# A change to a kernel

A Trainium2 kernel in raw Bass. Each change is traced through the code before it is run; then its result is given, and at the end why.

## The inputs

From the reference program:

~~~python
D_MODEL = 1024
BATCH = 1
SEQ = 256
DEPTH = 2
DN_HEADS = 8
DN_DK = 128
DN_DV = 128
DN_CONV = 4
DN_CHUNK = 64
SB_HEADS = 8
SB_DH = 64
SB_BLOCK = 128
D_FF = 3584
N_EXPERTS = 8
TOP_K = 2
MOE_BLOCK = 128
EPS = 1e-6
N_DENSE = (DEPTH + 1) // 2
N_MOE = DEPTH // 2
N_BRANCH = 2
DN_QK = DN_HEADS * DN_DK
DN_V = DN_HEADS * DN_DV
SB_W = SB_HEADS * SB_DH
_WIDTHS = (2 * DN_QK + DN_V, DN_V, DN_HEADS, DN_HEADS, SB_W, SB_W, SB_W, N_BRANCH * D_MODEL)
IN_COLS = sum(_WIDTHS)
SPLIT_AT = tuple(int(s) for s in np.cumsum(_WIDTHS)[:-1])
N_A_LAYERS = DEPTH // 2
N_B_LAYERS = DEPTH - N_A_LAYERS
D_FF_2 = 2816
RMS_EPS = 1e-6
S5_GROUP_CH = 16
S5_GROUPS = D_MODEL // S5_GROUP_CH
S5_STATE = 64
DT_MIN = 0.001
DT_MAX = 0.1
N_HEADS = 16
HEAD_DIM = D_MODEL // N_HEADS
N_KV_HEADS = 4
Q_PER_KV = N_HEADS // N_KV_HEADS
CMP_LEN = 32
CMP_STRIDE = 16
CMP_HIDDEN = 2 * HEAD_DIM
SEL_LEN = 64
SEL_TOPN = 8
WIN = 512
WIN_QB = 128
SEL_QB = 64
N_BRANCH_2 = 3
ATTN_SCALE = HEAD_DIM ** -0.5
def setup_inputs(seed=0):
    out = dict(first_inputs(seed))
    for name, value in second_inputs(seed + 1).items():
        if name != "x":
            out[name + "_2"] = value
    return out
def setup_inputs(seed=0):
    import zlib
    import numpy as np
    out = dict(_drawn_inputs(seed))
    spreads = {}
    factors = {'dn_out_norm': 4.417,
     'router_b': 4.964,
     'ffn1_norm_2': 4.886,
     'mix_norm_2': 6.028,
     'ffn2_norm_2': 5.365,
     's5_a_re_2': 64.0,
     's5_a_im_2': 2.705,
     's5_log_dt_2': 2.775,
     's5_b_re_2': 3.764,
     's5_b_im_2': 3.806,
     's5_c_re_2': 3.769,
     's5_c_im_2': 3.762,
     'kv_norm_2': 8.0,
     'k_norm_cmp_2': 36.566,
     'k_norm_slc_2': 8.0,
     'k_norm_win_2': 8.0,
     'cmp_pos_k_2': 8.0,
     'q_norm_2': 8.0,
     'cmp_pos_v_2': 8.0}
    for name, (base, spread) in spreads.items():
        noise = np.random.default_rng([zlib.crc32(name.encode()), seed]).standard_normal(out[name].shape)
        drawn = base * np.exp(spread * noise) if base else spread * noise
        out[name] = __import__('jax').numpy.asarray(drawn.astype(out[name].dtype))
    for name, factor in factors.items():
        out[name] = (out[name] * factor).astype(out[name].dtype)
    return out
~~~

## The kernel

This version passes the check below. Parts that the changes do not touch are left out, as marked.

~~~python
from contextlib import ExitStack
import concourse.bass as bass
from concourse import mybir
import numpy as np
F32 = mybir.dt.float32
U32 = mybir.dt.uint32
F32R = mybir.dt.float32r
ALU = mybir.AluOpType
ACT = mybir.ActivationFunctionType
AX = mybir.AxisListType.X
P = 128
TOK = 256
NT = TOK // P
D = 1024
KT = D // P
# ... lines 16 to 20 left out
BLK1 = FF1 // 256
BLK2 = FF2 // 256
# ... lines 23 to 28 left out
RING = 6
UNIT = 2048
TWO_PI = 2 * np.pi
def columns(spec):
    at, out = 0, {}
# ... lines 34 to 48 left out
FIRST = 8
UN = columns([("ada0", FIRST), ("w_in0", 30), ("up0", 6), ("w_out0", 4), ("ffn", 3 * BLK1),
              ("w_in1", 30), ("up1", 6), ("w_out1", 4), ("moe", 3 * BLK1 * EXPERTS),
              ("ffn1_0", 3 * BLK2), ("glu", 4), ("ffn2_0", 3 * BLK2), ("kv", 6), ("ffn1_1", 3 * BLK2),
              ("q", 4), ("w_o", 4), ("ffn2_1", 3 * BLK2)])
# ... lines 54 to 60 stand in the diff
FINAL_NORM = 4
def program(nc, A):
    ctx = ExitStack()
    with ctx:
        def sb(name, cols, dt=F32):
            return ctx.enter_context(nc.sbuf_tensor(name, [P, cols], dt))
        sems = {}
        def sem(name):
            if name not in sems:
                sems[name] = ctx.enter_context(nc.semaphore(name))
            return sems[name]
        ATTENTION = dict(attn_vector=("bias_tab", "cmp_src", "kv_sq", "hid_t", "kv_copied", "kc_sq", "kv_ms", "kc_ms", "kv_read",
# ... lines 73 to 80 left out
        def mixer(name, l):
            for group, names in MIXER.items():
                if name in names:
                    return sem(group), l * len(names) + names.index(name) + 1
        def at(name, count, stage=0, total=None):
            return sem(name), stage * (TOTAL[name] if total is None else total) + count
        with ExitStack() as plain:
            ring = [plain.enter_context(nc.sbuf_tensor(f"ring{r}", [P, UNIT], F32)) for r in range(RING)]
        ring_low = [sb(f"ring_low{r}", UNIT, F32R) for r in range(RING)]
# ... lines 90 to 92 left out
        WORK = 28160
        HB, FSB, FGB = WORK, WORK + 2048, WORK + 3072
        with nc.sbuf_tensor("before_gathered", [P, 8192], F32), nc.sbuf_tensor("gathered", [P, 8192], F32) as GATHERED:
            pass
        with nc.sbuf_tensor("big", [P, WORK], F32) as BIG, nc.sbuf_tensor("tail", [P, 4096], F32) as TAIL:
            pass
        PARTS = sb("parts", WORK, F32R)
        TAIL_PARTS = sb("tail_parts", 4096, F32R)
        H = TAIL[:, 0:KT * TOK]
# ... lines 102 to 111 left out
        PS = ctx.enter_context(nc.psum_tensor("banks", [P, 8 * 512], F32))
        bank = [PS[:, b * 512:(b + 1) * 512] for b in range(8)]
# ... lines 114 to 127 left out
        PROJ, CONV, SC = 0, 15360, 21504
        Z_, SBQ, SBK, SBV, GATES = 24 * TOK, 32 * TOK, 36 * TOK, 40 * TOK, 44 * TOK
        SLOT = dict(A=0, B=2048, C=4096, D=SC, E=SC + 2048, F=SC + 4096)
        SQ0 = HB
        EG, WT, ST = FSB, FGB, HB
        LTS, UBUF = HB, SLOT["D"]
        OD, OSB = SLOT["E"], SLOT["F"]
        ZB, VT = CONV + 2048, HB + 1024
        SP = (FSB, CONV + 5120, SBQ, SBQ + 768)
# ... lines 137 to 149 left out
        QB, OB, LG, PT, CPT = 0, 2048, 4096, 10240, HB
# ... lines 151 to 161 left out
        def big(off, width, p0=0, pn=P):
            if off >= WORK:
                return TAIL[p0:p0 + pn, off - WORK:off - WORK + width]
            return BIG[p0:p0 + pn, off:off + width]
        def parts(off, width):
# ... lines 167 to 177 stand in the diff
        NORM_BANK = (7, 7, 0, 7, 7, 7, 0, 4, 0, None, 0, 7)
        ROOM2 = dict(ffn1_0=ROOM_S5, ffn2_0=ROOM_GLU, ffn1_1=ROOM_KV)
# ... lines 180 to 190 stand in the diff
        def turned(area, b):
            return parts(area + b % 2 * 512 + TOK, TOK)
        MOE = UN["moe"]
        XHL = ((22528, 23552), (26624, WORK))
        XSLOT = (XW, XW + UNIT, XW + 2 * UNIT, SEL)
# ... lines 196 to 203 left out
        def loop_rounds(blocks):
            return (blocks - 3) // 2
        tab_dram = A["tab"]
        MIX_UNITS = 12
        WEIGH_OPS = 9
# ... lines 209 to 233 left out
        def _(sp):
# ... lines 235 to 242 left out
            for n in range(RING, 2 * RING):
                sp.wait_ge(sem("unit_done"), n - RING + 1)
# ... lines 245 to 250 left out
            with sp.Fori(2, whole) as m:
                for r in range(RING):
                    sp.wait_ge(sem("unit_done"), m * RING + (r + 1 - RING))
                    sp.dma_start(ring[r][:, :], A["wall"][m * RING + (r + LATER)]).then_inc(sem(f"loaded{r}"), 16)
            for n in range(whole * RING, MOE):
                sp.wait_ge(sem("unit_done"), n - RING + 1)
                sp.dma_start(ring[n % RING][:, :], A["wall"][n + LATER]).then_inc(sem(f"loaded{n % RING}"), 16)
            def pair_half(q, i, unit, k_half):
                r = (MOE + q) % RING
                sp.wait_ge(sem("unit_done"), i * 84 + (MOE + q - RING + 1))
# ... lines 261 to 263 left out
            def expert_units(i, e):
                for b in range(BLK1):
# ... lines 266 to 274 left out
                    sp.wait_ge(sem("unit_done"), i * 84 + (MOE + q + 2 - RING + 1))
# ... lines 276 to 284 left out
            first = -(-rest // RING)
            for n in range(rest, first * RING):
                sp.wait_ge(sem("unit_done"), n - RING + 1)
                sp.dma_start(ring[n % RING][:, :], A["wall"][n + LATER]).then_inc(sem(f"loaded{n % RING}"), 16)
            units = UN["width"]
            whole = units // RING
            with sp.Fori(first, whole) as m:
                for r in range(RING):
                    sp.wait_ge(sem("unit_done"), m * RING + (r + 1 - RING))
                    sp.dma_start(ring[r][:, :], A["wall"][m * RING + (r + LATER)]).then_inc(sem(f"loaded{r}"), 16)
            for n in range(whole * RING, units):
                sp.wait_ge(sem("unit_done"), n - RING + 1)
# ... lines 297 to 302 left out
        def _(pe):
# ... lines 304 to 307 left out
            def cols_unit(n, dst, kt=KT, tiles=2, src=H, rounds=0, width=TOK, src_off=0, normed=None, quarter=None):
                arrived(n, rounds)
                for t in range(tiles):
                    for k in range(kt):
                        if normed is not None and t == 0:
                            pe.wait_ge(*at("normed", k + 1, normed))
                        if quarter is not None and t == 0 and k % 2 == 0:
                            pe.wait_ge(*quarter(k // 2 + 1))
                        mm = pe.matmul(dst(t), tile(n, k * tiles + t),
# ... lines 317 to 324 stand in the diff
                        pe.wait_ge(*at("norm_sq", t // 2 + 1, SUMMED.index(i)))
                    mm = pe.matmul(half(b, 0), ones, big(SQ0 + t * TOK, TOK), start=(t == 0), stop=(t == KT - 1))
                mm.then_inc(sem("norm_sum"), 1)
            def ada():
                for n in range(FIRST):
# ... lines 330 to 337 left out
                    mm.then_inc(sem("unit_done"), 1)
# ... lines 339 to 353 left out
            def ada_later(first, count, o, col):
                pe.wait_ge(sem("ada_weighed"), (first + count) * WEIGH_OPS)
                for n in range(count):
                    for t in range(2):
                        c = col + 2 * n + t
                        mm = pe.matmul(o[:, c:c + 1], ada_sum(first + n)[:, t * P:(t + 1) * P], ones[:, 0:1], start=True, stop=True)
                mm.then_inc(sem("ada_summed"), 1)
            def product(o, high, low, in_high, in_low, start, stop, **kw):
# ... lines 362 to 375 stand in the diff
                    for k in range(KT):
                        beta_gates(l, k)
                with pe.Fori(0, 3) as i:
                    for u in range(RING):
                        pe.wait_ge(sem("evac"), l * 30 + i * RING + u + 1)
                        pe.wait_ge(sem("w_low"), i * RING + (SPLITS[f"w_in{l}"] + u + 1))
                        cols_split(UN[f"w_in{l}"] + u, lambda t: half(u, t), ROOM_MIX, f"w_in{l}" if u == 0 else None)
                for p in range(18, PROJECTIONS):
                    pe.wait_ge(sem("evac"), l * 30 + p + 1)
                    pe.wait_ge(sem("w_low"), SPLITS[f"w_in{l}"] + p + 1)
                    cols_split(UN[f"w_in{l}"] + p, lambda t: half(p % RING, t), ROOM_MIX)
# ... lines 387 to 395 left out
            def qkc(which, h, n):
                return big(CONV + (which * HEADS + h) * TOK + n * P, P)
            def delta(l):
                pe.wait_ge(sem("evac"), l * 30 + 36)
                pe.wait_ge(sem("con_rest"), CON_PARTS * 16)
                pe.wait_ge(*mixer("gu", l))
# ... lines 402 to 406 left out
                pe.wait_ge(*mixer("cum_read", l))
# ... lines 408 to 503 left out
                pe.wait_ge(*mixer("vnew0", l))
# ... lines 505 to 515 left out
                pe.wait_ge(*mixer("state", l))
                pe.wait_ge(*at("z_out", 6, l, 8))
                for h in range(HEADS):
                    o = bank[4 + h // 4][:, (h % 4) * P:(h % 4 + 1) * P]
                    pe.matmul(o, big(SLOT["F"] + (8 + h) * P, P), big(SLOT["D"] + (8 + h) * P, P), start=True, stop=False)
                    mm = pe.matmul(o, big(WT + h * P, P), big(ST + h * P, P), start=False, stop=True)
                mm.then_inc(mixer("vnew_ps1", l)[0], 1)
                pe.wait_ge(*mixer("q_dec", l))
                pe.wait_ge(*mixer("vt_out", l))
                pe.wait_ge(*mixer("vnew1", l))
                for h in range(HEADS):
                    o = bank[h // 2]
                    c = (h % 2) * TOK
                    pe.matmul(o[:, c:c + P], big(SLOT["A"] + h * P, P), big(SLOT["B"] + h * P, P), start=True, stop=True)
                    pe.matmul(o[:, c + P:c + 2 * P], big(ST + h * P, P), qkc(0, h, 1), start=True, stop=False)
                    mm = pe.matmul(o[:, c + P:c + 2 * P], big(SLOT["A"] + (8 + h) * P, P), big(SLOT["B"] + (8 + h) * P, P),
# ... lines 532 to 545 left out
            def stick(l):
                for h in range(HEADS):
                    if h % 2 == 0:
                        pe.wait_ge(*at("stick_p", h // 2 + 1, l, 4))
                    p0 = 64 * (h % 2)
                    o = bank[2 + h // 4][p0:p0 + 64, ((h // 2) % 2) * TOK:((h // 2) % 2 + 1) * TOK]
                    pe.matmul(o, big(VT + h * 64, 64), big(ZB + h * 384, TOK), start=True, stop=False)
                    mm = pe.matmul(bank[2 + h // 4][p0:p0 + 64, ((h // 2) % 2) * TOK + P:((h // 2) % 2 + 1) * TOK],
                                   big(VT + 512 + h * 64, 64), big(ZB + h * 384 + TOK, P), start=False, stop=True)
                mm.then_inc(mixer("stick_ps", l)[0], 1)
# ... lines 556 to 570 stand in the diff
                    for t in range(2):
                        for k in range(k0, k0 + 4):
                            if t == 0 and k % 2 == 0:
                                pe.wait_ge(*at("mixed", k // 2 + 1, l, 4))
                            mm = pe.matmul(half(0, t), tile(n, k * 2 + t), big(SLOT["D"] + k * TOK, TOK), start=(k == 0 and t == 0),
# ... lines 576 to 582 stand in the diff
                    for o in range(KT):
                        mm = pe.matmul(half(4 + o // 2, o % 2), ring[n % RING][:, (f * KT + o) * P:(f * KT + o + 1) * P],
                                       FG[:, par2 * 512 + f * TOK:par2 * 512 + (f + 1) * TOK],
                                       start=(first and f == 0 and o % 2 == 0), stop=True, skip_group_check=True)
                mm.then_inc(sem("unit_done"), 1)
            def slots_up(i, q, k_half, block, xh, xl):
# ... lines 589 to 591 left out
                for kk in range(4):
                    k = 4 * k_half + kk
                    mm = product(bank[block % 2][:, :], parts(xh + k * P, P), parts(xl + k * P, P),
                                 view(PARTS, slot_at(q) + kk * TOK, [[1024, 2], [1, TOK]]),
                                 view(ring_low[r], kk * TOK, [[1024, 2], [1, TOK]]), k == 0, k == KT - 1)
                mm.then_inc(sem("unit_done"), 1)
            def slots_down(i, q, block, b, acc):
# ... lines 599 to 601 left out
                high = parts(slot_at(q), UNIT)
                for f in range(2):
                    for c in range(2):
                        w = slice(f * 1024 + c * 512, f * 1024 + (c + 1) * 512)
                        mm = product(bank[acc + c][:, :], turned(FSB, b)[:, f * P:(f + 1) * P],
                                     turned(FGB, b)[:, f * P:(f + 1) * P], high[:, w], ring_low[r][:, w],
                                     b == 0 and f == 0, True, skip_group_check=True)
                mm.then_inc(sem("unit_done"), 1)
# ... lines 610 to 674 left out
            def dense_up(i, q, block):
# ... lines 676 to 683 left out
                mm.then_inc(sem("unit_done"), 2)
# ... lines 685 to 710 left out
            def ffn_split(name, blocks, base, room):
                n, sp0, b0 = UN[name], SPLITS[name], SPLIT_BLOCKS[name]
                def step(p, i=0):
# ... lines 714 to 719 left out
                    pe.wait_ge(sem("w_low"), i * RING + (sp0 + p + 1))
# ... lines 721 to 724 left out
                    else:
# ... lines 726 to 744 left out
                        mm.then_inc(sem("unit_done"), 1)
# ... lines 746 to 764 left out
            for l in range(LAYERS):
# ... lines 766 to 796 left out
                pe.wait_ge(sem("count"), 1)
# ... lines 798 to 818 left out
            def glu_row(k):
                pe.wait_ge(sem("y_gelu"), k + 1)
                for u in range(2):
# ... lines 822 to 827 left out
                    if k == KT - 1:
                        mm.then_inc(sem("unit_done"), 1)
# ... lines 830 to 1006 left out
        def _(ve):
            def lk(ins):
                link(ve, "vector_step", ins)
            def tt(out, a, b, op):
                return ve.tensor_tensor(out, a, b, op)
            def norm_v(i, scale_off, shift, dst=None, split=None, room=ROOM):
                dst = H if dst is None else dst
                def h_low(c):
                    ve.wait_ge(*at("h_high", c + 1, INPUTS[split]))
                    if split[:4] == "w_in":
                        ve.wait_ge(*at("ba", c + 1, i // 2))
                    tt(parts(HB + c * 512, 512), H[:, c * 512:(c + 1) * 512], parts(h_high(room) + c * 512, 512).bitcast(F32),
                       ALU.subtract).then_inc(sem("h_low"), 1)
# ... lines 1020 to 1032 left out
            def w_low(n, count, room, i=0):
                ve.wait_ge(sem("w_high"), i * RING + count)
                r = n % RING
                tt(ring_low[r][:, :], ring[r][:, :], parts(w_high(room, n), UNIT).bitcast(F32), ALU.subtract)\
                    .then_inc(sem("w_low"), 1)
            def ffn_split_v(name, blocks, base, room, beside=None):
                n, sp0, b0 = UN[name], SPLITS[name], SPLIT_BLOCKS[name]
                def step(p, i=0):
                    which, b = unit_role(p)
                    g = (b % 2) * 512
                    if which == 1:
                        ve.wait_ge(sem("silu"), i * 2 + (base + b + 1))
                        ve.wait_ge(sem("unit_done"), i * RING + (n + p + 1))
# ... lines 1046 to 1065 left out
            def slots_low(i, q):
                ve.wait_ge(sem("x_high"), i * 84 + (q + 1))
                r = (MOE + q) % RING
                tt(ring_low[r][:, :], ring[r][:, :], parts(slot_at(q), UNIT).bitcast(F32), ALU.subtract).then_inc(sem("x_low"), 1)
# ... lines 1070 to 1074 left out
            def slots_gate(i, q, block):
                g = block % 2 * 512
                ve.wait_ge(sem("silu"), i * 28 + (BLK1 + block + 1))
                ve.wait_ge(sem("unit_done"), i * 84 + (MOE + q + 1))
# ... lines 1079 to 1141 left out
            def dense_gate(i, q, block):
                g = block % 2 * 512
                ve.wait_ge(sem("silu"), i * 28 + (BLK1 + block + 1))
                ve.wait_ge(sem("unit_done"), i * 84 + (MOE + q + 1))
                tt(FG[:, g:g + 512], FS[:, g:g + 512], bank[2 * (block % 2) + 1][:, :], ALU.mult).then_inc(sem("gated"), 1)
            def dense_expert_v(i, e):
# ... lines 1148 to 1152 left out
                ve.wait_ge(sem("unit_done"), i * 84 + (MOE + last + 1))
# ... lines 1154 to 1228 left out
            def weigh(u, done, rounds):
                ve.wait_ge(sem(f"loaded{u}"), rounds * 16 + 16 * (done // RING + 1))
                if not (isinstance(rounds, int) and done < 2):
                    ve.wait_ge(sem("unit_done"), rounds * RING + (done - 1))
                for k in range(KT):
# ... lines 1234 to 1237 left out
                    else:
                        ve.wait_ge(sem("weighted"), rounds * (RING * KT) + (done * KT + k - 1))
                        ve.scalar_tensor_tensor(acc, w, ADA_C[:, k:k + 1], acc, ALU.mult, ALU.add).then_inc(sem("weighted"), 1)
            def weigh_later(n):
                s, w, loads = ada_slot(n)
                ve.wait_ge(sem(f"ada_loaded{s}"), 16 * loads)
                done = n * WEIGH_OPS
                acc = (ada_sum(n), big(FSB + TOK, TOK) if n < MIX_UNITS else big(ADA_FFN + 28 * TOK, TOK))
                for k in range(KT):
                    if k < 2:
                        if n and k:
                            ve.wait_ge(sem("ada_weighed"), done)
                        ve.tensor_scalar(acc[k % 2], w[:, k * TOK:(k + 1) * TOK], ADA_C[:, k:k + 1], None, ALU.mult)\
                            .then_inc(sem("ada_weighed"), 1)
                    else:
                        ve.wait_ge(sem("ada_weighed"), done + k - 1)
                        ve.scalar_tensor_tensor(acc[k % 2], w[:, k * TOK:(k + 1) * TOK], ADA_C[:, k:k + 1], acc[k % 2],
                                                ALU.mult, ALU.add).then_inc(sem("ada_weighed"), 1)
                ve.wait_ge(sem("ada_weighed"), done + KT)
# ... lines 1257 to 1264 left out
            def first_norm(name):
                def h_low(c):
                    ve.wait_ge(sem("h_high"), c + 1)
                    ve.wait_ge(sem("ba"), c + 1)
                    tt(parts(HB + c * 512, 512), H[:, c * 512:(c + 1) * 512],
                       parts(h_high(ROOM_MIX) + c * 512, 512).bitcast(F32), ALU.subtract).then_inc(sem("h_low"), 1)
# ... lines 1271 to 1274 left out
                for j in range(4):
                    ve.wait_ge(sem("unit_done"), 2 * j + 2)
# ... lines 1277 to 1293 left out
            def x_ready(b, name, blocks, stage):
                if b < 3:
                    ve.wait_ge(*at("bank_out", b + 1, stage))
                else:
                    ve.wait_ge(sem("unit_done"), UN[name] + 3 * blocks)
            def mod(l, part, t=0, w=8):
                return MOD[:, l * 48 + part * 8 + t:l * 48 + part * 8 + t + w]
            for l in range(LAYERS):
# ... lines 1302 to 1314 left out
                ve.scalar_tensor_tensor(SM[:, 32:48], SM[:, 16:32], -1.0, SM[:, 16:32], ALU.mult, ALU.max).then_inc(mixer("a_abs", l)[0], 1)
# ... lines 1316 to 1340 left out
                for p in range(8, PROJECTIONS):
# ... lines 1342 to 1351 left out
                    elif p < 22:
                        x = (p - 20) * 2048
                        ve.wait_ge(*at("conv_silu", p - 19, l, 3))
                        tt(big(SLOT["A"] + x, 2048), big(CONV + x, 2048), big(CONV + x, 2048), ALU.mult).then_inc(sem("qk_sq"), 1)
                    elif p in (23, 24, 28, 29):
                        tap(2, (23, 24, 28, 29).index(p))
                    else:
                        x = (p - 26) * 2048
                        ve.wait_ge(*at("qk_rs", p - 25, l, 2))
                        tt(big(CONV + x, 2048), big(CONV + x, 2048), big(SLOT["A"] + x, 2048), ALU.mult).then_inc(sem("qk_normed"), 1)
                ve.wait_ge(*at("qk_normed", 2, l, 2))
                ve.wait_ge(sem("con_rest"), CON_PARTS * 16)
                tt(view(BIG, SLOT["A"], [[P, 16], [1, P]]), view(CON, CC["upper"], [[0, 16], [1, P]]),
                   view(SM, 64, [[1, 16], [0, P]]), ALU.mult).then_inc(mixer("gu", l)[0], 1)
# ... lines 1366 to 1374 left out
                ve.tensor_copy(SM[:, 80:112], bank[4][:, 0:32]).then_inc(mixer("cum_read", l)[0], 1)
                ve.wait_ge(*mixer("cum_read", l))
                for b in range(4):
                    x = b * 512
                    ve.wait_ge(*at("gr", b + 1, l, 4))
                    tt(chains(SLOT["B"] + x, 4), view(bank[b], 0, [[P, 4], [1, P]]), view(SM, 80 + 4 * b, [[1, 4], [0, P]]),
                       ALU.subtract).then_inc(sem("gr_read"), 1)
                    ve.wait_ge(*at("gr_read", b + 1, l, 4))
                    ve.scalar_tensor_tensor(chains(SLOT["C"] + x, 4), chains(SLOT["B"] + x, 4), 0.0, each(RS, P, 4),
                                            ALU.max, ALU.add).then_inc(sem("decay_arg"), 1)
                tt(SM[:, 112:128], SM[:, 96:112], SM[:, 80:96], ALU.subtract).then_inc(mixer("kd_arg", l)[0], 1)
# ... lines 1386 to 1389 left out
                        ins = ve.scalar_tensor_tensor(big(SLOT["D"] + c * P, P), bank[4 + b][:, (c % 4) * P:(c % 4 + 1) * P],
                                                      SM[:, c:c + 1], big(SLOT["C"] + c * P, P), ALU.mult, ALU.mult)
# ... lines 1392 to 1398 left out
                for s in range(6):
                    for q in range(4):
                        ve.wait_ge(*at("level_p", 4 * s + q + 1, l, 24))
                        inverse = big(SLOT["E" if s < 5 else "F"] + q * 512, 512)
                        tt(inverse, inverse, bank[6 + q % 2][:, :], ALU.subtract).then_inc(sem("level_t"), 1)
                    if s == 0:
                        ve.scalar_tensor_tensor(chains(SLOT["B"], 16), chains(SLOT["B"], 16), 0.0, each(RS, 0, 16),
                                                ALU.min, ALU.add).then_inc(mixer("u_arg", l)[0], 1)
# ... lines 1407 to 1409 left out
                    elif s == 2:
# ... lines 1411 to 1413 left out
                        tt(qv, qv, view(BIG, EG, [[P, 8], [1, P]]), ALU.mult).then_inc(mixer("q_dec", l)[0], 1)
# ... lines 1415 to 1426 left out
                for i, (which, b) in enumerate(((2, 0), (2, 1), (1, 0), (1, 1), (1, 2), (1, 3), (2, 2), (2, 3))):
                    ve.wait_ge(*at("kvt", i + 1, l, 8))
                    scale = 4 * b if which == 2 else (128 if b < 2 else 144) + 4 * b
                    tt(chains(SLOT["C" if which == 1 else "D"] + b * 512, 4), view(bank[4 * (which - 1) + b], 0, [[P, 4], [1, P]]),
# ... lines 1431 to 1433 left out
                ve.tensor_copy(big(SLOT["A"] + 512, 512), bank[1][:, :]).then_inc(mixer("vnew0", l)[0], 1)
# ... lines 1435 to 1438 left out
                ve.tensor_copy(big(ST + 512, 512), bank[1][:, :]).then_inc(mixer("state", l)[0], 1)
# ... lines 1440 to 1443 left out
                ve.tensor_copy(big(VT + 512, 512), bank[3][:, :]).then_inc(mixer("vt_out", l)[0], 1)
# ... lines 1445 to 1447 left out
                ve.tensor_copy(big(SLOT["A"] + 1536, 512), bank[5][:, :]).then_inc(mixer("vnew1", l)[0], 1)
# ... lines 1449 to 1454 left out
                def delta_out(b):
# ... lines 1456 to 1458 left out
                    ve.scalar_tensor_tensor(big(OD + b * 512, 512), e, par("dn_out_norm", 1, l), big(Z_ + b * 512, 512),
                                            ALU.mult, ALU.mult).then_inc(sem("od"), 1)
# ... lines 1461 to 1463 left out
                stick_arg(2)
                delta_out(1)
                stick_arg(3)
                delta_out(2)
# ... lines 1468 to 1488 stand in the diff
                    if t % 2:
                        ins.then_inc(sem("x_new"), 1)
                lk(ve.scalar_tensor_tensor(NSC[:, :], mod(l, 4), 1.0, par("norm_ffn", 8, l * 8), ALU.add, ALU.mult))
                norm_v(norms, None, True, split="ffn" if l == 0 else None)
                norms += 1
                if l == 0:
                    ffn_split_v("ffn", BLK1, 0, ROOM, weigh_beside)
                    mod_later(2, bank[1][:, 0:24], 40, 24)
                    for t in range(KT):
                        x_ready(t // 2, "ffn", BLK1, 0)
# ... lines 1499 to 1508 left out
                tt(view(SM, 48, [[1, 2]]), view(SM, 17, [[8, 2]]), view(SM, 16, [[8, 2]]), ALU.subtract).then_inc(sem("route_arg"), 1)
# ... lines 1510 to 1513 left out
                for first, o in enumerate((FIRST_IS, SECOND_IS)):
                    for n in range(NT):
                        ins = ve.tensor_scalar(SM[:, o + 8 * n:o + 8 * n + 8], con("iota", 8),
                                               SM[:, 32 + first + 8 * n:33 + first + 8 * n], None, ALU.is_equal)
# ... lines 1518 to 1529 left out
                ve.tensor_copy(SMU[:, 24:25], SM[:, COUNT:COUNT + 1]).then_inc(sem("count"), 1)
# ... lines 1531 to 1548 left out
                ve.wait_ge(sem("count"), 1)
# ... lines 1550 to 1557 left out
            def ffn2(name, l, last=False):
                nonlocal norms, done_blocks
                which = name[:4] + "_norm"
                room = ROOM2.get(name, ROOM)
# ... lines 1562 to 1599 left out
            def s5_matrices(p):
# ... lines 1601 to 1608 left out
                def src(i):
# ... lines 1610 to 1612 left out
                def dst(off):
# ... lines 1614 to 1688 left out
            def kv_copy(u):
                ve.wait_ge(sem("unit_done"), UN["kv"] + u + 1)
# ... lines 1691 to 1789 left out
            for u in range(4):
                ve.wait_ge(sem("unit_done"), UN["q"] + u + 1)
# ... lines 1792 to 1809 left out
            lk(tt(c3, c3, view(SM, 0, [[1, 32], [0, NCMP]]), ALU.subtract))
# ... lines 1811 to 1831 left out
            for b in range(4):
                ve.wait_ge(sem("unit_done"), UN["w_o"] + b + 1)
                tt(X[:, b * 512:(b + 1) * 512], X[:, b * 512:(b + 1) * 512], bank[b][:, :], ALU.add).then_inc(sem("x_new"), 1)
            ffn2("ffn2_1", 1, last=True)
        @stage.scalar
        def _(se):
# ... lines 1838 to 1846 stand in the diff
                def step(p, i=0):
                    which, b = unit_role(p)
                    g = (b % 2) * 512
                    if p + 2 < 3 * blocks:
                        w_hi(n + p + 2, room, i)
                    if which == 0:
                        se.wait_ge(sem("unit_done"), i * RING + (n + p + 1))
# ... lines 1854 to 1856 left out
                    if which == 1:
                        se.wait_ge(sem("gated"), i * 2 + (base + b + 1))
                        act(parts(FSB + g, 512), FG[:, g:g + 512], ACT.Copy).then_inc(sem("g_high"), 1)
                for p in range(5):
                    step(p)
                    if p == 4 and name == "ffn1_1":
                        kv_rest()
                with se.Fori(0, loop_rounds(blocks)) as i:
                    for p in range(5, 11):
                        step(p, i)
                for p in range(5 + 6 * loop_rounds(blocks), 3 * blocks - 1):
                    step(p)
            def norm_s(i, shift=None, split=None, room=ROOM):
                if split is not None and i:
                    w_hi(UN[split], room)
# ... lines 1872 to 1879 left out
                if split is not None and i:
                    w_hi(UN[split] + 1, room)
                if i in SUMMED:
                    se.wait_ge(*at("norm_sum", 1, SUMMED.index(i)))
                    lk(act(LNB[:, :], bank[NORM_BANK[i]][:, 0:TOK], ACT.Ln, bias=EPSB[:, 0:1], scale=1 / D))
                    act(RS[:, :], LNB[:, :], ACT.Exp, scale=-0.5).then_inc(sem("norm_rs"), 1)
                for t in range(KT):
# ... lines 1887 to 1893 left out
                    if split is not None and t % 2:
                        c = t // 2
                        se.wait_ge(*at("normed", t + 1, i))
                        act(parts(h_high(room) + c * 512, 512), H[:, c * 512:(c + 1) * 512], ACT.Copy).then_inc(sem("h_high"), 1)
# ... lines 1898 to 1902 left out
            def slots_high(i, q):
                r = (MOE + q) % RING
                se.wait_ge(sem(f"loaded{r}"), i * (14 * 16) + 16 * ((MOE + q) // RING + 1))
                if q >= 4:
                    se.wait_ge(sem("unit_done"), i * 84 + (MOE + q - 3))
                act(parts(slot_at(q), UNIT), ring[r][:, :], ACT.Copy).then_inc(sem("x_high"), 1)
# ... lines 1909 to 1911 left out
            def expert_silu(i, q, block, width):
                g = block % 2 * 512
                se.wait_ge(sem("unit_done"), i * 84 + (MOE + q + 1))
                se.wait_ge(sem("gated"), i * 28 + (BLK1 + block - 1))
                src = bank[block % 2][:, 0:TOK] if width == TOK else bank[2 * (block % 2)][:, :]
                act(FS[:, g:g + width], src, ACT.Silu).then_inc(sem("silu"), 1)
            def slots_expert_s(i, e):
                units = 3 * BLK1 * EXPERTS
                for b in range(BLK1):
# ... lines 1921 to 1927 left out
                    act(turned(FSB, b), bank[6 + b % 2][:, 0:TOK], ACT.Copy).then_inc(sem("x_turned_high"), 1)
# ... lines 1929 to 1936 left out
                se.wait_ge(sem("unit_done"), i * 84 + (MOE + last + 1))
# ... lines 1938 to 1983 left out
            for l in range(LAYERS):
# ... lines 1985 to 1987 left out
                def evacuate(p, dst):
# ... lines 1989 to 1991 left out
                    se.wait_ge(sem("unit_done"), i * RING + (UN[name] + u + 1))
                    act(dst, bank[u % RING][:, :], ACT.Copy).then_inc(sem("evac"), 1)
# ... lines 1994 to 2002 left out
                se.wait_ge(*mixer("a_abs", l))
# ... lines 2004 to 2010 left out
                for p in range(12, PROJECTIONS):
# ... lines 2012 to 2029 left out
                    if p == 24:
                        se.wait_ge(*at("qk_log", 8, l, 8))
                        act(big(SLOT["B"], 2048), big(SLOT["B"], 2048), ACT.Exp, scale=-0.5).then_inc(sem("qk_rs"), 1)
                for b in range(4):
                    se.wait_ge(*at("decay_arg", b + 1, l, 4))
                    act(big(SLOT["C"] + b * 512, 512), big(SLOT["C"] + b * 512, 512), ACT.Exp, scale=-1.0).then_inc(sem("decay_l"), 1)
# ... lines 2036 to 2038 left out
                se.wait_ge(*mixer("kd_arg", l))
# ... lines 2040 to 2042 left out
                for b in range(4):
                    se.wait_ge(*at("kk", 5 + b, l, 8))
                    act(big(SLOT["A"] + b * 512, 512), bank[b][:, :], ACT.Copy).then_inc(sem("qk_out"), 1)
                for b in range(4):
                    se.wait_ge(*at("lt", b + 1, l, 4))
                    act(big(SLOT["C"] + b * 512, 512), bank[4 + b][:, :], ACT.Copy).then_inc(sem("lt_out"), 1)
                for s in range(6):
                    for q in range(4):
                        se.wait_ge(*at("level_u", 4 * s + q + 1, l, 24))
                        act(big(UBUF + q * 512, 512), bank[q][:, :], ACT.Copy).then_inc(sem("level_uc"), 1)
                        se.wait_ge(*at("level_turned", 4 * s + q + 1, l, 24))
                        act(big(SLOT["F"] + q * 512, 512), bank[4 + q % 2][:, :], ACT.Copy).then_inc(sem("level_f"), 1)
                    if s == 1:
                        se.wait_ge(*mixer("u_arg", l))
                        act(big(SLOT["B"], 2048), big(SLOT["B"], 2048), ACT.Exp).then_inc(mixer("u_exp", l)[0], 1)
# ... lines 2058 to 2072 left out
                act(big(WT, 512), bank[2][:, :], ACT.Copy, scale=-1.0)
                act(big(WT + 512, 512), bank[3][:, :], ACT.Copy, scale=-1.0).then_inc(mixer("w_neg", l)[0], 1)
# ... lines 2075 to 2083 left out
                for b in range(4):
                    se.wait_ge(*at("o_sum", b + 1, l, 4))
                    act(big(SLOT["E"] + b * 512, 512), bank[4 + b][:, :], ACT.Ln, bias=EPSB[:, 0:1], scale=1 / P).then_inc(sem("o_log"), 1)
                    se.wait_ge(*at("o_log", b + 1, l, 4))
                    act(big(SLOT["E"] + b * 512, 512), big(SLOT["E"] + b * 512, 512), ACT.Exp, scale=-0.5).then_inc(sem("o_rs"), 1)
# ... lines 2089 to 2094 stand in the diff
                    ffn_split_s("ffn", BLK1, 0, ROOM)
                    continue
                for b in range(4):
                    se.wait_ge(sem("hn_ps"), b + 1)
                    if b == 1:
                        se.wait_ge(sem("route_arg"), 1)
                        act(SM[:, 48:50], SM[:, 48:50], ACT.Exp).then_inc(sem("route_exp"), 1)
                    act(parts(HN_HIGH + b * 512, 512), bank[4 + b][:, :], ACT.Copy).then_inc(sem("hn_high"), 1)
                se.wait_ge(sem("count"), 1)
# ... lines 2104 to 2111 left out
            def ffn2(name):
                nonlocal norms, done_blocks
                room = ROOM2.get(name, ROOM)
                norm_s(norms, split=name, room=room)
                norms += 1
                ffn_split_s(name, BLK2, done_blocks, room)
                done_blocks += BLK2
            ffn2("ffn1_0")
# ... lines 2120 to 2125 left out
            for k in range(KT):
                if k:
                    se.wait_ge(sem("scanned"), k)
                act(view(SM, MAG + 1, [[TOK, 4], [1, TOK - 1]]), view(SM, 192 + 4 * k, [[1, 4], [0, TOK - 1]]), ACT.Copy)\
# ... lines 2130 to 2132 left out
                act(big(D_DIAG + k % 4 * P, P), ident, ACT.Copy, scale=par("s5_d", 1, k)).then_inc(sem("s5_scalar"), 1)
# ... lines 2134 to 2136 left out
            for u in range(4):
                se.wait_ge(sem("unit_done"), UN["glu"] + u + 1)
                act(big(SLOT["D"] + u * 512, 512), bank[(6, 7, 0, 1)[u]][:, :], ACT.Sigmoid).then_inc(sem("glu_sig"), 1)
# ... lines 2140 to 2203 left out
        def _(po):
# ... lines 2205 to 2211 left out
            for n in range(MIX_UNITS):
                if n < 2:
                    po.wait_ge(sem("unit_done"), FIRST)
# ... lines 2215 to 2224 left out
                        po.tensor_tensor(view(BIG, LTS + q * 512, [[P, 4], [1, P]]), view(BIG, SLOT["C"] + q * 512, [[P, 4], [1, P]]),
                                         view(CON, CC["level"] + (s + 1) * P, [[0, 4], [1, P]]), ALU.mult).then_inc(sem("level_mask"), 1)
# ... lines 2227 to 2249 left out
def laid_out(inputs):
    a = {k: np.asarray(v) for k, v in inputs.items()}
    def cols(w, kt=KT, tiles=2):
# ... lines 2253 to 2264 left out
    at = 0
# ... lines 2266 to 2338 left out
    def first(w):
# ... lines 2340 to 2393 left out
~~~

## The check

Each version is built for the chip and then run in the instruction-level simulator with its race detector on. The run must end, and the outputs must be finite and agree with the reference within bounds. A version can fail by a data race, a semaphore race, a deadlock, NaN or inf, wrong values, a read of memory that it has not written, or a refusal by the build. The simulator fills memory that was never written with NaN and refuses most reads of bytes that still belong to an earlier tile.

## Change 1, to the kernel above

~~~diff
--- before.py
+++ after.py
@@ -54,7 +54,7 @@
 NUNITS = UN["width"] + LATER
 TOTAL = dict(norm_sq=4, norm_sum=1, norm_rs=1, normed=8, x_new=4, ba=4, h_low=4, h_high=4, bank_out=3)
 SUMMED = (0, 1, 2, 3, 4, 5, 6, 7, 8, 10, 11)
-MIXER = dict(mixer_v=("a_abs", "gu", "cum_read", "kd_arg", "u_arg", "q_dec", "vnew0", "state", "vt_out", "vnew1", "stick_out"),
+MIXER = dict(mixer_v=("a_abs", "gu", "cum_read", "kd_arg", "u_arg", "q_dec", "vnew0", "state", "vt_out", "vnew1", ),
              mixer_s=("beta_exp", "a_ln", "decay_exp", "u_exp", "w_neg"),
              mixer_p=("cum", "vnew_ps", "w_ps", "state_ps", "vt_ps", "vnew_ps1", "stick_ps"))
 UPDATED = (1, 2, 3, 4, 6, 7, 8, 10, 11)
@@ -167,11 +167,14 @@
             if off >= WORK:
                 return TAIL_PARTS[:, off - WORK:off - WORK + width]
             return PARTS[:, off:off + width]
+        def half(b, t):
+            return bank[b][:, t * TOK:(t + 1) * TOK]
         def w_high(room, n):
             return room[n % 2]
         def h_high(room):
             return room[2]
         ROOM = ROOM_MIX = (SLOT["E"], SLOT["D"], SLOT["F"])
+        ROOM_UP, ROOM_OUT, SUM_LOW, OSB_HIGH = (0, CONV, SLOT["C"]), (0, CONV + 2048, SLOT["C"]), SLOT["B"], OSB + 1024
         ROOM_GLU = (11264, 13312, 23552)
         ROOM_S5 = (S5P, BBT, 26112)
         ROOM_KV = (3072, 5120, 7168)
@@ -180,11 +183,13 @@
         PROJECTIONS = 30
         SPLITS, SPLIT_BLOCKS = {}, {}
         splits = blocks_before = 0
-        for name, count in (("w_in0", 0), ("ffn", BLK1), ("w_in1", 0), ("ffn1_0", BLK2), ("ffn2_0", BLK2), ("ffn1_1", BLK2),
-                            ("ffn2_1", BLK2)):
+        for name, count, blocks in (("w_in0", PROJECTIONS, 0), ("od0", 5, 0), ("osb0", 0, 0), ("mixed0", 3, 0), ("ffn", 3 * BLK1, BLK1),
+                                    ("w_in1", PROJECTIONS, 0), ("od1", 5, 0), ("osb1", 0, 0), ("mixed1", 3, 0),
+                                    ("ffn1_0", 3 * BLK2, BLK2), ("ffn2_0", 3 * BLK2, BLK2), ("ffn1_1", 3 * BLK2, BLK2),
+                                    ("ffn2_1", 3 * BLK2, BLK2)):
             SPLITS[name], SPLIT_BLOCKS[name] = splits, blocks_before
-            splits += 3 * count if count else PROJECTIONS
-            blocks_before += count
+            splits += count
+            blocks_before += blocks
         INPUTS = {name: i for i, name in enumerate(SPLITS)}
         def unit_role(p):
             return (p % 2, p // 2) if p < 4 else (2, 0) if p == 4 else ((p - 5) % 3, 2 + (p - 5) // 3)
@@ -317,8 +322,6 @@
                                        src[:, src_off + k * width:src_off + (k + 1) * width],
                                        start=(k == 0), stop=(k == kt - 1))
                 mm.then_inc(sem("unit_done"), 1)
-            def half(b, t):
-                return bank[b][:, t * TOK:(t + 1) * TOK]
             def norm(i, b):
                 for t in range(KT):
                     if t % 2 == 0:
@@ -362,14 +365,14 @@
                 pe.matmul(o, high, in_high, start=start, stop=False, **kw)
                 pe.matmul(o, high, in_low, start=False, stop=False, **kw)
                 return pe.matmul(o, low, in_high, start=False, stop=stop, **kw)
-            def cols_split(n, dst, room, first=None):
+            def cols_split(n, dst, room, first=None, low=HB):
                 for t in range(2):
                     for k in range(KT):
                         if first is not None and t == 0 and k % 2 == 0:
                             pe.wait_ge(*at("h_low", k // 2 + 1, INPUTS[first]))
                         c = (k * 2 + t) * P
                         mm = product(dst(t), parts(w_high(room, n) + c, P), ring_low[n % RING][:, c:c + P],
-                                     parts(h_high(room) + k * TOK, TOK), parts(HB + k * TOK, TOK), k == 0, k == KT - 1)
+                                     parts(h_high(room) + k * TOK, TOK), parts(low + k * TOK, TOK), k == 0, k == KT - 1)
                 mm.then_inc(sem("unit_done"), 1)
             def project(l):
                 if l:
@@ -556,15 +559,22 @@
             def combine(l):
                 n = UN[f"up{l}"]
                 pe.wait_ge(*at("stick_arg", 2, l, 8))
-                for u in range(4):
-                    if u == 1:
-                        stick(l)
+                cols_unit(n, lambda t: half(0, t), src=BIG, src_off=OD, quarter=lambda b: at("od", b, l, 4))
+                stick(l)
+                for u in range(1, 4):
                     if u == 2:
-                        pe.wait_ge(*mixer("stick_out", l))
-                    cols_unit(n + u, lambda t: half(u, t), src=BIG, src_off=OD,
-                              quarter=None if u else lambda b: at("od", b, l, 4))
+                        pe.wait_ge(*at("h_low", 4, INPUTS[f"osb{l}"]))
+                    pe.wait_ge(sem("w_low"), SPLITS[f"od{l}"] + u)
+                    cols_split(n + u, lambda t: half(u, t), ROOM_UP, f"od{l}" if u == 1 else None, SUM_LOW)
                 for u in range(2):
-                    cols_unit(n + 4 + u, lambda t: half(4 + 2 * u + t // 2, t % 2), kt=4, tiles=4, src=BIG, src_off=OSB)
+                    pe.wait_ge(sem("w_low"), SPLITS[f"od{l}"] + 4 + u)
+                    for t in range(4):
+                        for k in range(4):
+                            c = (k * 4 + t) * P
+                            mm = product(half(4 + 2 * u + t // 2, t % 2), parts(w_high(ROOM_UP, n + 4 + u) + c, P),
+                                         ring_low[(n + 4 + u) % RING][:, c:c + P], parts(OSB_HIGH + k * TOK, TOK),
+                                         parts(OSB + k * TOK, TOK), k == 0, k == 3)
+                    mm.then_inc(sem("unit_done"), 1)
                 n = UN[f"w_out{l}"]
                 arrived(n)
                 for k0 in (0, 4):
@@ -576,7 +586,8 @@
                                            stop=(k == KT - 1), skip_group_check=True)
                 mm.then_inc(sem("unit_done"), 1)
                 for u in range(1, 4):
-                    cols_unit(n + u, lambda t: half(u, t), src=BIG, src_off=SLOT["D"])
+                    pe.wait_ge(sem("w_low"), SPLITS[f"mixed{l}"] + u)
+                    cols_split(n + u, lambda t: half(u, t), ROOM_OUT, f"mixed{l}" if u == 1 else None, SUM_LOW)
             def down(n, par2, first=False, rounds=0):
                 arrived(n, rounds)
                 for f in range(2):
@@ -1468,21 +1479,35 @@
                 delta_out(3)
                 for h in range(4, HEADS):
                     stick_arg(h)
-                ve.wait_ge(*mixer("stick_ps", l))
-                ve.tensor_copy(big(OSB, 512), bank[2][:, :])
-                ve.tensor_copy(big(OSB + 512, 512), bank[3][:, :]).then_inc(mixer("stick_out", l)[0], 1)
+                def sum_low(name, source):
+                    for b in range(4):
+                        ve.wait_ge(*at("h_high", b + 1, INPUTS[name]))
+                        tt(parts(SUM_LOW + b * 512, 512), big(source + b * 512, 512),
+                           parts(h_high(ROOM_UP) + b * 512, 512).bitcast(F32), ALU.subtract).then_inc(sem("h_low"), 1)
                 n = UN[f"up{l}"]
+                sum_low(f"od{l}", OD)
+                w_low(n + 1, SPLITS[f"od{l}"] + 1, ROOM_UP)
+                for c in range(4):
+                    ve.wait_ge(*at("h_high", c + 1, INPUTS[f"osb{l}"]))
+                    tt(parts(OSB + c * TOK, TOK), half(2 + c // 2, c % 2), parts(OSB_HIGH + c * TOK, TOK).bitcast(F32), ALU.subtract)                        .then_inc(sem("h_low"), 1)
+                w_low(n + 2, SPLITS[f"od{l}"] + 2, ROOM_UP)
                 for b in range(4):
                     ve.wait_ge(sem("unit_done"), n + b + 1)
                     tt(big(SLOT["D"] + b * 512, 512), bank[b][:, :], big(GATES + b * 512, 512), ALU.mult)
+                    if b:
+                        w_low(n + 2 + b, SPLITS[f"od{l}"] + 2 + b, ROOM_UP)
+                w_low(n + 7, SPLITS[f"mixed{l}"] + 1, ROOM_OUT)
                 for b in range(4):
                     if b % 2 == 0:
                         ve.wait_ge(sem("unit_done"), n + 5 + b // 2)
                     lk(tt(big(SLOT["E"] + b * 512, 512), bank[4 + b][:, :], big(GATES + 2048 + b * 512, 512), ALU.mult))
                     tt(big(SLOT["D"] + b * 512, 512), big(SLOT["D"] + b * 512, 512), big(SLOT["E"] + b * 512, 512), ALU.add)\
                         .then_inc(sem("mixed"), 1)
+                sum_low(f"mixed{l}", SLOT["D"])
                 n = UN[f"w_out{l}"]
                 for t in range(KT):
+                    if t in (0, 2):
+                        w_low(n + 2 + t // 2, SPLITS[f"mixed{l}"] + 2 + t // 2, ROOM_OUT)
                     ve.wait_ge(sem("unit_done"), n + t // 2 + 1)
                     ins = ve.scalar_tensor_tensor(X[:, t * TOK:(t + 1) * TOK], bank[t // 2][:, (t % 2) * TOK:(t % 2 + 1) * TOK],
                                                   mod(l, 2, t, 1), X[:, t * TOK:(t + 1) * TOK], ALU.mult, ALU.add)
@@ -1838,9 +1863,9 @@
             act = se.activation
             def lk(ins):
                 link(se, "scalar_step", ins)
-            def w_hi(n, room, i=0):
+            def w_hi(n, room, i=0, done=1):
                 se.wait_ge(sem(f"loaded{n % RING}"), i * 16 + 16 * (n // RING + 1))
-                se.wait_ge(sem("unit_done"), i * RING + (n - 1))
+                se.wait_ge(sem("unit_done"), i * RING + (n - done))
                 act(parts(w_high(room, n), UNIT), ring[n % RING][:, :], ACT.Copy).then_inc(sem("w_high"), 1)
             def ffn_split_s(name, blocks, base, room):
                 n, b0 = UN[name], SPLIT_BLOCKS[name]
@@ -2089,6 +2114,25 @@
                 for j in range(4):
                     se.wait_ge(*at("stick_arg", 2 * j + 2, l, 8))
                     act(big(ZB + j * 768, 768), big(ZB + j * 768, 768), ACT.Exp).then_inc(sem("stick_p"), 1)
+                def sum_high(b, source):
+                    act(parts(h_high(ROOM_UP) + b * 512, 512), big(source + b * 512, 512), ACT.Copy).then_inc(sem("h_high"), 1)
+                n = UN[f"up{l}"]
+                for b in range(4):
+                    se.wait_ge(*at("od", b + 1, l, 4))
+                    sum_high(b, OD)
+                w_hi(n + 1, ROOM_UP)
+                w_hi(n + 2, ROOM_UP)
+                se.wait_ge(*mixer("stick_ps", l))
+                for c in range(4):
+                    act(parts(OSB_HIGH + c * TOK, TOK), half(2 + c // 2, c % 2), ACT.Copy).then_inc(sem("h_high"), 1)
+                for u in range(3, 6):
+                    w_hi(n + u, ROOM_UP)
+                w_hi(n + 7, ROOM_OUT, done=2)
+                for b in range(4):
+                    se.wait_ge(*at("mixed", b + 1, l, 4))
+                    sum_high(b, SLOT["D"])
+                w_hi(n + 8, ROOM_OUT)
+                w_hi(n + 9, ROOM_OUT)
                 norm_s(norms, (l, 3), split="ffn" if l == 0 else None)
                 norms += 1
                 if l == 0:
~~~

### Trace

1. The diff, hunk by hunk.
- `MIXER`: `stick_out` leaves `mixer_v`, which now has 10 names per layer.
- `half` moves to program scope.
- New column offsets: `ROOM_UP` = (0, 15360, 4096), `ROOM_OUT` = (0, 17408, 4096), `SUM_LOW` = 2048, `OSB_HIGH` = 25600 + 1024 = 26624.
- `SPLITS` and `INPUTS` gain `od`, `osb` and `mixed` per layer, which shifts the counts of `w_high`, `w_low`, `h_high` and `h_low`.
- The local `half` in the TensorE stream is removed.
- `cols_split` takes a `low` offset.
- `combine`: with n = `UN["up{l}"]`, units n+1..n+5 and n+7..n+9 become split products. Banks 0–7 are used as before.
- VectorE: the copies of banks 2 and 3 go. `sum_low`, four subtractions from halves of banks 2 and 3, and eight `w_low` calls come.
- `w_hi` takes `done`.
- ScalarE: `sum_high`, four copies from halves of banks 2 and 3, and eight `w_hi` calls are added.

2. Counts. `UN["up0"]` = 8 + 30 = 38. The stride of 84 units for two experts gives BLK1 = 14, so `up1` = 48 + 42 + 30 = 120. Both are even, so odd units use `room[1]` and even units `room[0]`.
`SPLITS`: od0 30, mixed0 35, ffn 38, w_in1 80, od1 110, mixed1 115, ffn1_0 118.
ScalarE in layer 0 issues `w_hi` for 39..43 (`w_high` 31..35) and 45, 46, 47 (36..38).
VectorE calls `w_low` for 39 (31), 40 (32), 41, 42, 43 at b = 1, 2, 3 (33..35), 45 (36), 46 at t = 0 (37) and 47 at t = 2 (38).
TensorE waits for `w_low` 31, 32, 33, then 34, 35, then 36..38. All three streams name the same unit at each value.
`INPUTS`: od0 1, osb0 2, mixed0 3, ffn 4. Each stage gives four `h_high` and four `h_low` increments, in the order od (5..8), osb (9..12), mixed (13..16) on both engines. This matches `TOTAL` = 4.
`mixer_v`: the three uses of `stick_out` in the diff are all removed, and `mixer` recomputes values from `len(names)`.

3. Can the waits form a cycle? Layer 0.
- Unit 38 needs `od` 1..4 and `stick_arg` 2, then `unit_done` = 39. `stick` needs `stick_p`, issued on ScalarE before the new block.
- `w_hi(39)` waits `unit_done` ≥ 38 and `w_hi(40)` waits ≥ 39. Both are met.
- Unit 39 needs `w_low` 31 and `h_low` 5..8, the first new VectorE work.
- Unit 40 needs `h_low` 12 and `w_low` 32. These rest on `stick_ps` and `w_hi(40)`, which precede unit 39 in dependence.
- `w_hi(41..43)` wait for 40, 41, 42. VectorE at b waits 39 + b and then splits unit 40 + b, so it runs one unit ahead of TensorE's need.
- `w_hi(45, done=2)` waits 43, which is unit 42 finished. Its ring slot 45 % 6 = 3 is reloaded after `unit_done` 40.
- Unit 44 needs `arrived(n)` and `mixed`. `w_low(46)` needs `unit_done` 45, which unit 44 gives. `w_low(47)` needs 46 from unit 45, whose `w_low` 36 and `h_low` 13..16 come earlier on VectorE.
Every wait is fed by earlier work, so the printed lines hold no deadlock.

4. Are the weight rooms overwritten while in use?
- 15360..17408 held q, read by `qkc(0, h, 1)`, and 0..2048 held `SLOT["A"]`. Both are read by the last printed matmuls of `delta`. ScalarE has waited `stick_arg` and `od` 4 before `w_hi(39)`. The lines that tie `o_sum` and `od` to those matmuls are left out.
- Units 39, 41, 43 share 15360. `w_hi(41)` waits 40 (unit 39 done) and `w_hi(43)` waits 42.
- Units 40, 42, 46 share 0, with waits 41 and 45.
- 17408..19456 lies in `ZB`, read by `stick`. ScalarE's `se.wait_ge(*mixer("stick_ps", l))` precedes `w_hi(45)`. Unit 43 still reads 15360..17408, a disjoint range, which makes `done=2` safe. `w_hi(47)` waits 46, so unit 45 has finished.

5. Are the input halves ordered?
- `sum_high(b, OD)` writes 4096 + 512b after `od` b+1. `sum_low` writes 2048 + 512b after `h_high`.
- The second round follows `mixed` b+1, which follows `unit_done` ≥ 43. Units 39..41, the readers of both areas, are complete by then.
- VectorE's write of `SLOT["E"]` over `OD` follows `h_high` 8 and unit 38.
- `OSB` 25600..26624 and `OSB_HIGH` 26624..27648 lie below `WORK` = 28160. Both are written through `parts` before units 42 and 43, behind the wait for `h_low` 12.
- TensorE's earlier reads of `SLOT["F"]` finish before `stick_ps`, because the Trainium skill (TensorE: Matmul & The Clock Gate) states that matmuls end in program order.

6. Operand legality. The new subtraction has one PSUM input, `half(2 + c // 2, c % 2)`, and one SBUF input starting at partition 0, with an SBUF output. In units 42 and 43 the group t = 0 (12 matmuls) ends before t = 1 starts in the same bank, so no open sum loses its bits.

7. Banks 2 and 3 against TensorE. Unit 40 writes bank 2 and unit 41 writes bank 3, both after `pe.wait_ge(*at("h_low", 4, INPUTS[f"osb{l}"]))`. That wait covers VectorE's four reads and, through `h_high` 9..12, ScalarE's four. The write side is ordered.

8. Banks 2 and 3 between ScalarE and VectorE: do two engines touch one bank without order?
ScalarE issues four copies with no wait between them:
`act(parts(OSB_HIGH + c * TOK, TOK), half(2 + c // 2, c % 2), ACT.Copy).then_inc(sem("h_high"), 1)`.
VectorE waits `at("h_high", c + 1, INPUTS[f"osb{l}"])` and then reads the same half.
- c = 0: VectorE waits for 9 and reads bank 2, columns 0..255. ScalarE's c = 1 copy reads bank 2, columns 256..511, and signals 10. VectorE has not waited for 10, and ScalarE waits for nothing from VectorE.
- c = 1: waits 10, both ScalarE reads of bank 2 are complete.
- c = 2: waits 11 and reads bank 3, columns 0..255, while ScalarE's c = 3 copy of bank 3 is unordered.
- c = 3: waits 12, ordered.
All these reads span 128 partitions, so they share every quadrant. The Trainium skill (PSUM — Partial Sum Buffer) states that any two engines on one bank and quadrant at once collide, a ScalarE read with a VectorE read included, also at disjoint columns, and that guards must go by bank.
The overlap is the likely schedule. VectorE's previous work, `w_low(39)`, does not depend on `stick_ps`, so VectorE can already be waiting when value 9 arrives and ScalarE starts c = 1. Before the change only VectorE read these banks at this point. The missing order holds on every schedule.

9. Remaining places. VectorE's reads of `bank[b]` follow `unit_done` n+b+1, while TensorE works on the next bank. Units 45..47 rewrite banks 1..3 after the `mixed` waits of unit 44. The following `norm_s` uses E, D and F behind `w_hi` waits 47 and 48. The placement of `ada_slot` is left out. Layer 1 repeats the pattern with n = 120.

10. Weighing. Counts, wait cycles, SBUF rooms and accumulation groups close on printed lines. One fault stands: the unordered ScalarE and VectorE reads of bank 2, then bank 3, first met in layer 0's `combine`. The bytes are disjoint and both accesses are reads, so a pass is possible if the detector tracks bytes only. The forecast is a failure by PSUM bank conflict.

Verdict before the run: it fails with a data race (chance of passing: 38 in 100).

### Result

The version failed with a data race.

~~~text
PsumBankConflict: PSUM bank conflict (core 0): DVE READ(banks) and the earlier Activation READ(banks) both use PSUM bank 2, partitions 0-31, and nothing orders them: the earlier instruction is Activation instruction #202 and engine DVE is only synchronized with Activation instructions through #201.
Prior Instruction I-22538 : ACT Activation out=[dt.float32r@parts_set+26880:[[28160, 128], [1, 256]]] in=[dt.float32@banks_set+1280:[[4096, 128], [1, 256]], 0, 1, 0] func=ActivationFunctionType.Copy  update:S[h_high]++1
Current Instruction I-17854 : DVE TensorTensor wait:S[h_high]>=9 out=[dt.float32r@parts_set+25600:[[28160, 128], [1, 256]]] in=[dt.float32@banks_set+1024:[[4096, 128], [1, 256]], dt.float32@parts_set+26624:[[28160, 128], [1, 256]]] op=AluOpType.subtract  update:S[h_low]++1
~~~

## Trying a fix

Step 8 found it: the DVE subtraction for c = 0 waits `h_high` >= 9, while Activation instruction #202, the c = 1 copy, still reads bank 2. The repair must make VectorE wait per bank: value 10 for bank 2, value 12 for bank 3.

~~~diff
--- before.py
+++ after.py
@@ -1489,5 +1489,5 @@
                 w_low(n + 1, SPLITS[f"od{l}"] + 1, ROOM_UP)
                 for c in range(4):
-                    ve.wait_ge(*at("h_high", c + 1, INPUTS[f"osb{l}"]))
+                    ve.wait_ge(*at("h_high", c - c % 2 + 2, INPUTS[f"osb{l}"]))
                     tt(parts(OSB + c * TOK, TOK), half(2 + c // 2, c % 2), parts(OSB_HIGH + c * TOK, TOK).bitcast(F32), ALU.subtract)                        .then_inc(sem("h_low"), 1)
                 w_low(n + 2, SPLITS[f"od{l}"] + 2, ROOM_UP)
~~~

The waits become 10, 10, 12, 12, so both ScalarE copies of a bank finish before VectorE reads it. ScalarE's four copies wait for nothing from VectorE, so no cycle arises, and no count changes. Unit 40 still follows `h_low` 12. The remaining risk is a later conflict hidden by this stop, in the split units 41 to 47, the reused rooms or layer 1; the printed lines show none. Chance of passing: 82 in 100.

The patched version passed the check.

The run confirms that waits of 10, 10, 12, 12 (30, 30, 32, 32 in layer 1) close the conflict and that no other objection follows in the simulator; the patched version was not run on a chip. It cures the fault, giving up only the overlap of the two engines within one bank. The bank 3 half was not tested alone. The try's "must" says too much: a wait on ScalarE for VectorE's read of the first half of a bank, before the copy of the second half, would order the pair too. The forecast's "split units 41 to 47" counts unit 44, which still takes plain matmuls from `tile(n, k * 2 + t)`.

## Why change 1 failed

The Trainium skill (PSUM — Partial Sum Buffer) gives the rule that decides the case: order between engines has to be kept per bank and quadrant, even for two reads at disjoint columns. Before the change VectorE alone read the `stick` result, with two `tensor_copy` lines behind `stick_ps`, so no second reading engine had to be ordered against it; TensorE, which rewrites the banks, waited for `stick_out`. On a chip the run would be harmed when the reads overlap: that page reports `PSUM_COLLISION` and wrong read data (not run here).

The trace in hindsight. Step 8 decided it and holds. The doubt in step 10, whether the detector tracks bytes only, is settled: the message names a bank and partitions for two reads at disjoint columns. Step 10 says too much where it holds that the SBUF rooms close on printed lines, since step 4 rested on left-out lines tying `od` to the last matmuls of `delta`, and step 9 left the placement of `ada_slot` open. The second pair of step 8, bank 3 at c = 2, never came to a message of its own; the patched version removes it with the wait for 12. The patched version raised no objection to any of these places in the simulator.

To carry over. When a change lets two engines access a PSUM result piece by piece, with one semaphore count per piece, map each piece to its bank and quadrants. Check that every access of one engine is ordered, before or after, against every access of the other to the same bank and quadrant, not only to the same columns.
